# A change to a kernel

A Trainium2 kernel in raw Bass for eight cores. Each change is traced through the code before it is run; then its result is given, and at the end why.

## The reference

~~~python
import jax, jax.numpy as jnp
from jax import lax
import numpy as np
D_MODEL = 1024
BATCH = 8
SEQ = 2048
DEPTH = 1
CHUNK = 64
N_META = 16
Q_BLOCK = 128
N_HEADS_A = 8
HEAD_DIM_A = 64
ATTN_WIDTH = N_HEADS_A * HEAD_DIM_A
KV_LATENT = 128
IDX_HEADS = 8
IDX_DIM = 32
TOPK_MAX = 256
ATTN_SCALE = HEAD_DIM_A ** -0.5
IDX_SCALE = (IDX_HEADS ** -0.5) * (IDX_DIM ** -0.5)
POOL_WINDOWS = (2, 4, 8, 16)
POOL_WIDTH = 512
POOL_GROUP = POOL_WIDTH // len(POOL_WINDOWS)
IN_SIZES = (ATTN_WIDTH, KV_LATENT, IDX_HEADS * IDX_DIM, IDX_DIM, IDX_HEADS, POOL_WIDTH, 2 * D_MODEL)
IN_WIDTH = sum(IN_SIZES)
N_GROUPS = 4
EXPERTS_PER_GROUP = 8
TOP_E = 2
EXPERT_HIDDEN = 256
EPS = 1e-6
kernel_name = 'hybrid_dsa_pool_hmoe_stream_block'
def _rmsnorm(x, g):
    xf = x.astype(jnp.float32)
    y = xf * lax.rsqrt(jnp.mean(xf * xf, axis=-1, keepdims=True) + EPS)
    return (y * g.astype(jnp.float32)).astype(x.dtype)
def _chunk_ids(n):
    p = jnp.arange(n, dtype=jnp.int32)
    return jnp.where(p < N_META, 0, 1 + (p - N_META) // CHUNK)
def _sparse_attention(q_abs, iq, iw, c, ik, w_uv, k_top):
    B, T, _ = c.shape
    nb = -(-T // Q_BLOCK)
    pad = nb * Q_BLOCK - T
    key_chunk = _chunk_ids(T)
    q_chunk = _chunk_ids(nb * Q_BLOCK).reshape(nb, Q_BLOCK)
    def to_blocks(a):
        a = jnp.pad(a, [(0, 0), (0, pad)] + [(0, 0)] * (a.ndim - 2))
        return jnp.moveaxis(a.reshape((B, nb, Q_BLOCK) + a.shape[2:]), 1, 0)
    def block(args):
        qa, qi, qw, qc = args
        admissible = key_chunk[None, :] <= qc[:, None]
        rel = jax.nn.relu(jnp.einsum('bqhd,bsd->bqhs', qi, ik))
        score = jnp.einsum('bqhs,bqh->bqs', rel, qw)
        score = jnp.where(admissible[None], score, -jnp.inf)
        _, sel = lax.top_k(score, k_top)
        valid = key_chunk[sel] <= qc[None, :, None]
        c_sel = jax.vmap(lambda cb, ib: cb[ib])(c, sel)
        logits = jnp.einsum('bqhc,bqkc->bqhk', qa, c_sel).astype(jnp.float32) * ATTN_SCALE
        logits = jnp.where(valid[:, :, None, :], logits, -jnp.inf)
        p = jax.nn.softmax(logits, axis=-1).astype(c.dtype)
        o_lat = jnp.einsum('bqhk,bqkc->bqhc', p, c_sel)
        o = jnp.einsum('bqhc,chd->bqhd', o_lat, w_uv)
        return o.reshape(B, Q_BLOCK, ATTN_WIDTH)
    out = lax.map(block, (to_blocks(q_abs), to_blocks(iq), to_blocks(iw), q_chunk))
    return jnp.moveaxis(out, 0, 1).reshape(B, nb * Q_BLOCK, ATTN_WIDTH)[:, :T]
def _multiscale_pool(v, w_pool, pool_scale):
    B, T, _ = v.shape
    G = len(POOL_WINDOWS)
    vg = v.reshape(B, T, G, POOL_GROUP).astype(jnp.float32)
    cs = jnp.concatenate([jnp.zeros((B, 1, G, POOL_GROUP), jnp.float32), jnp.cumsum(vg, axis=1)], axis=1)
    pos = jnp.arange(1, T + 1, dtype=jnp.float32)
    outs = []
    for g, w in enumerate(POOL_WINDOWS):
        csg = cs[:, :, g]
        lower = jnp.concatenate([jnp.zeros((B, w - 1, POOL_GROUP), jnp.float32), csg[:, :T - w + 1]], axis=1)
        mean = (csg[:, 1:] - lower) / jnp.minimum(pos, float(w))[None, :, None]
        outs.append(mean - vg[:, :, g])
    d = jnp.stack(outs, axis=2).astype(v.dtype)
    y = jnp.einsum('btgc,gcd->btgd', d, w_pool).reshape(B, T, POOL_WIDTH)
    return y * pool_scale
def _hier_moe(u, w_gr, b_gr, w_er, b_er, w_gate, w_up, w_down):
    B, T, D = u.shape
    uf = u.reshape(B * T, D)
    g_logits = (uf @ w_gr).astype(jnp.float32) + b_gr.astype(jnp.float32)
    g_probs = jax.nn.softmax(g_logits, axis=-1)
    g_sel = jnp.argmax(g_logits, axis=-1)
    p_g = jnp.take_along_axis(g_probs, g_sel[:, None], axis=1)[:, 0]
    e_logits = jnp.einsum('nd,dge->nge', uf, w_er).astype(jnp.float32) + b_er.astype(jnp.float32)
    e_sel = jnp.take_along_axis(e_logits, g_sel[:, None, None], axis=1)[:, 0]
    top_v, top_i = lax.top_k(e_sel, TOP_E)
    p_e = jax.nn.softmax(top_v, axis=-1)
    within = jnp.sum(jax.nn.one_hot(top_i, EXPERTS_PER_GROUP, dtype=jnp.float32) * p_e[..., None], axis=1)
    gate = (jax.nn.one_hot(g_sel, N_GROUPS, dtype=jnp.float32)[:, :, None]
            * within[:, None, :] * p_g[:, None, None]).astype(u.dtype)
    y = jnp.zeros_like(uf)
    for g in range(N_GROUPS):
        hg = jax.nn.silu(jnp.einsum('nd,edf->nef', uf, w_gate[g])) * jnp.einsum('nd,edf->nef', uf, w_up[g])
        y = y + jnp.einsum('nef,efd->nd', hg * gate[:, g, :, None], w_down[g])
    return y.reshape(B, T, D)
def setup_inputs(seed: int = 0) -> dict:
    key = jax.random.key(seed)
    ks = jax.random.split(key, 21)
    f32 = jnp.float32
    D, L = D_MODEL, DEPTH
    nrm = lambda k, shape, fan: jax.random.normal(k, shape, f32) * (fan ** -0.5)
    gain = lambda k, shape: 1.0 + 0.02 * jax.random.normal(k, shape, f32)
    return {
        'x': jax.random.normal(ks[0], (BATCH, SEQ, D), f32),
        'meta_tokens': jax.random.normal(ks[1], (N_META, D), f32),
        'norm1_g': gain(ks[2], (L, D)),
        'w_in': nrm(ks[3], (L, D, IN_WIDTH), D),
        'kv_norm_g': gain(ks[4], (L, KV_LATENT)),
        'w_uk': nrm(ks[5], (L, KV_LATENT, N_HEADS_A, HEAD_DIM_A), KV_LATENT),
        'w_uv': nrm(ks[6], (L, KV_LATENT, N_HEADS_A, HEAD_DIM_A), KV_LATENT),
        'w_pool': nrm(ks[7], (L, len(POOL_WINDOWS), POOL_GROUP, POOL_GROUP), POOL_GROUP),
        'pool_scale': gain(ks[8], (L, POOL_WIDTH)),
        'w_branch_attn': nrm(ks[9], (L, ATTN_WIDTH, D), ATTN_WIDTH),
        'w_branch_pool': nrm(ks[10], (L, POOL_WIDTH, D), POOL_WIDTH),
        'w_out': nrm(ks[11], (L, D, D), D),
        'norm2_g': gain(ks[12], (L, D)),
        'w_group_router': nrm(ks[13], (L, D, N_GROUPS), D),
        'b_group_router': 0.01 * jax.random.normal(ks[14], (L, N_GROUPS), f32),
        'w_expert_router': nrm(ks[15], (L, D, N_GROUPS, EXPERTS_PER_GROUP), D),
        'b_expert_router': 0.01 * jax.random.normal(ks[16], (L, N_GROUPS, EXPERTS_PER_GROUP), f32),
        'w_expert_gate': nrm(ks[17], (L, N_GROUPS, EXPERTS_PER_GROUP, D, EXPERT_HIDDEN), D),
        'w_expert_up': nrm(ks[18], (L, N_GROUPS, EXPERTS_PER_GROUP, D, EXPERT_HIDDEN), D),
        'w_expert_down': nrm(ks[19], (L, N_GROUPS, EXPERTS_PER_GROUP, EXPERT_HIDDEN, D), EXPERT_HIDDEN),
        'final_norm_g': gain(ks[20], (D,)),
    }
def reference(x, meta_tokens, norm1_g, w_in, kv_norm_g, w_uk, w_uv, w_pool, pool_scale,
              w_branch_attn, w_branch_pool, w_out, norm2_g, w_group_router, b_group_router,
              w_expert_router, b_expert_router, w_expert_gate, w_expert_up, w_expert_down,
              final_norm_g):
    B, S, D = x.shape
    k_top = min(TOPK_MAX, S // 4)
    meta = jnp.broadcast_to(meta_tokens.astype(x.dtype)[None], (B, N_META, D))
    h = jnp.concatenate([meta, x], axis=1)
    T = S + N_META
    split_at = [int(v) for v in np.cumsum(IN_SIZES)[:-1]]
    for l in range(DEPTH):
        u = _rmsnorm(h, norm1_g[l])
        q, c, iq, ik, iw, pv, gates = jnp.split(u @ w_in[l], split_at, axis=-1)
        q = q.reshape(B, T, N_HEADS_A, HEAD_DIM_A)
        c = _rmsnorm(c, kv_norm_g[l])
        q_abs = jnp.einsum('bthd,chd->bthc', q, w_uk[l])
        iq = iq.reshape(B, T, IDX_HEADS, IDX_DIM)
        iw = iw * IDX_SCALE
        attn = _sparse_attention(q_abs, iq, iw, c, ik, w_uv[l], k_top)
        pool = _multiscale_pool(pv, w_pool[l], pool_scale[l])
        g_attn, g_pool = jnp.split(jax.nn.sigmoid(gates), 2, axis=-1)
        merged = g_attn * (attn @ w_branch_attn[l]) + g_pool * (pool @ w_branch_pool[l])
        h = h + merged @ w_out[l]
        h = h + _hier_moe(_rmsnorm(h, norm2_g[l]), w_group_router[l], b_group_router[l],
                          w_expert_router[l], b_expert_router[l], w_expert_gate[l],
                          w_expert_up[l], w_expert_down[l])
    return _rmsnorm(h, final_norm_g)[:, N_META:]
~~~

## The kernel

This version passes the check below. Parts that the changes do not touch are left out, as marked.

~~~python
import math
from contextlib import ExitStack
import numpy as np
import concourse.bass as bass
import concourse.mybir as mybir
from concourse.bass_utils import run_bass_kernel_spmd
F32 = mybir.dt.float32
BF16 = mybir.dt.bfloat16
ALU = mybir.AluOpType
AF = mybir.ActivationFunctionType
AX = mybir.AxisListType
P = 128
D = 1024
KC = 8
NT = 16
TX = 2048
T = 2064
EPS = 1e-6
ATTN_SCALE = 64 ** -0.5
# ... lines 20 to 24 left out
N_EXP = 32
I32 = mybir.dt.int32
CAP = 192
FAR = 1.0e6
HW = D + 2
# ... lines 30 to 43 left out
        self.dma = dma
class Prog:
# ... lines 46 to 55 left out
    def B(self, *key):
        b = self.bufs.get(key)
        if b is None:
            b = Buf(key)
            self.bufs[key] = b
        return b
# ... lines 62 to 96 left out
    def op(self, eng, fn, reads=(), writes=()):
        ps = [b for b in reads if b.name[0] == 'psum']
        if ps:
            writes = list(writes) + [b for b in ps if b not in writes]
            reads = [b for b in reads if b.name[0] != 'psum']
        idx = len(self.ops[eng])
        tok = ('c', eng, idx)
        waits = self._resolve(eng, self._deps(reads, writes))
        self.ops[eng].append(Op(fn, waits, None))
        self._commit(tok, eng, reads, writes)
        return tok
    def dma(self, q, out, in_, reads=(), writes=(), **kw):
        return self.start_dma(q, lambda e: e.dma_start(out=out, in_=in_, **kw), reads, writes)
    def gather(self, out, table, idx, limit, reads=(), writes=()):
        return self.start_dma('pool', lambda e: e.indirect_dma_start(
            out=out, out_offset=None, in_=table, in_offset=bass.IndirectOffsetOnAxis(ap=idx, axis=0),
            bounds_check=self.limit(e, limit), oob_is_err=False), reads, writes)
    def scatter(self, table, idx, in_, limit, reads=(), writes=()):
        return self.start_dma('pool', lambda e: e.indirect_dma_start(
            out=table, out_offset=bass.IndirectOffsetOnAxis(ap=idx, axis=0), in_=in_, in_offset=None,
            bounds_check=self.limit(e, limit), oob_is_err=False), reads, writes)
# ... lines 118 to 121 left out
    def start_dma(self, q, fn, reads, writes):
# ... lines 123 to 133 left out
        self.ops[q].append(Op(fn, waits, did))
# ... lines 135 to 137 left out
    def barrier(self):
# ... lines 139 to 148 left out
        for e in ENGS:
            mine = set(t for t in toks if not (t[0] == 'c' and t[1] == e and e == 'pe'))
            waits = self._resolve(e, mine)
            if waits:
                self.ops[e].append(Op(None, waits, None))
    def branch_on(self, flag, deps):
        for e in ENGS:
            waits = self._resolve(e, self._deps(deps, ()))
            self.ops[e].append(Op(None, waits, None))
# ... lines 158 to 164 left out
        self.first = ({e: self.ops[e][self.cut[e]:] for e in ENGS}, self.dma_info)
# ... lines 166 to 225 left out
def mk_ap(base, extra_off, dims):
    return bass.AP(base.tensor, base.offset + extra_off, dims)
def pstep(ap):
    return ap.ap[0][0]
def build(debug=None):
# ... lines 231 to 234 left out
    def din(name, shape):
        return nc.dram_tensor(name, list(shape), F32, kind="ExternalInput").ap()
# ... lines 237 to 265 left out
    hrow_d = nc.dram_tensor("h_rows", [TX, HW], F32, kind="Internal").ap()
    out_d = nc.dram_tensor("out", [TX, D], F32, kind="ExternalOutput").ap()
    dbg_out = {}
    pg = Prog(nc)
    B = pg.B
    with ExitStack() as es:
# ... lines 272 to 280 left out
        def carve(nm, dtype, shape):
            h, nb = arenas[nm]
            esz = 2 if dtype == BF16 else 4
            n = 1
            for s in shape[1:]:
                n *= s
            off = (cursor[nm] + 63) // 64 * 64
            assert off + n * esz <= nb, (nm, off, n * esz, nb, shape)
            cursor[nm] = off + n * esz
            hv = h if dtype == F32 else h.bitcast(dtype)
            ap = hv[0:shape[0], off // esz: off // esz + n]
            if len(shape) == 3:
                ap = ap.rearrange("p (a b) -> p a b", a=shape[1])
            elif len(shape) == 4:
                ap = ap.rearrange("p (a b c) -> p a b c", a=shape[1], b=shape[2])
            return ap
        def carve_at(nm, off, dtype, shape):
            save = cursor[nm]
            cursor[nm] = off
            ap = carve(nm, dtype, shape)
            assert (off + 63) // 64 * 64 == off
            cursor[nm] = save
            return ap
        for nm in arenas:
            reset(nm)
        banks = [es.enter_context(nc.psum_tensor("ps%d" % i, [P, 512], F32)) for i in range(8)]
        banks_bf = [b.bitcast(BF16) for b in banks]
        PB = [B('psum', i) for i in range(8)]
        uT = carve('R0', BF16, [P, KC, T])
        off_idle = (cursor['R0'] + 63) // 64 * 64
        gbc = [carve('R0', F32, [P, D]) for _ in range(2)]
# ... lines 312 to 314 left out
        junk_off = (cursor['R0'] + 63) // 64 * 64
# ... lines 316 to 404 left out
        eps_t = carve('R0', F32, [P, 1])
# ... lines 406 to 674 left out
        for x_ in range(N_EXP):
# ... lines 676 to 856 left out
            def weigh(n_):
                pg.op('dve', lambda e: e.scalar_tensor_tensor(
                    out=dds[:, n_ - 1:n_], in0=cnts[:, n_ - 1:n_], scalar=KTOP - 0.5, in1=Wc[:, n_ - 1:n_],
                    op0=ALU.is_ge, op1=ALU.mult), reads=[CNT[n_], WC[0]], writes=[DD[n_]])
# ... lines 861 to 960 left out
        def load_wg(grp, w=()):
            s_ = grp % 2
# ... lines 963 to 972 left out
        for p in range(-4, NT):
            steps = []
# ... lines 975 to 982 left out
            if p >= 0:
                g0 = first_of_p[p]
                steps = [(0.95, ('D', g)) for g in range(g0, g0 + 2 * (ordr[p] + 2))]
# ... lines 986 to 1004 left out
            acc, done = 0.0, 0
# ... lines 1006 to 1008 left out
            for n, (w, (kind, what)) in enumerate(body):
                if kind == 'S':
                    what()
                else:
# ... lines 1013 to 1016 left out
                    if attend_values(what):
                        pp, q = flow[what][0], flow[what][1]
# ... lines 1019 to 1026 left out
                done = max(done, upto)
# ... lines 1028 to 1038 left out
        w_out = carve('R2', BF16, [P, 8, D])
        off_wout_end = cursor['R2']
        sA = [carve('R2', F32, [P, 512]) for _ in range(2)]
        sP = [carve('R2', F32, [P, 512]) for _ in range(2)]
        run_tail = stop_after >= 5
        w_r = carve_at('R2', 12288, BF16, [P, KC, 36])
# ... lines 1045 to 1064 stand in the diff
        def load_x(t):
            j, s = walk[t], t % 8
            pg.dma('sp', xr[s], x_d[128 * j:128 * (j + 1), :], writes=[B('xr', s, 0), B('xr', s, 1)])
        if run_tail:
            for t in range(4):
                load_x(t)
            load_w(0)
# ... lines 1072 to 1131 left out
        flag = carve('R2', I32, [P, 1])
        far = carve('R2', F32, [P, 1])
        gate_all = carve('R2', F32, [P, NT, 32])
        xsel = [carve_at('R0', stats_off, BF16, [P, NT, 64]),
                carve_at('R2', cursor['R2'] - 2048, BF16, [P, NT, 64])]
        assert cursor['R2'] <= 16384
        cursor['R2'] = off_wout_end
# ... lines 1139 to 1153 stand in the diff
        sqj = carve_at('R1', 28672, BF16, [P, D])
        ohx = [carve_at('R0', off_idle + 2048 * i, F32, [P, NT, 32]) for i in range(2)]
        RT = 12288
        rconst = carve_at('R1', RT, F32, [P, 560])
        tri_bf = carve_at('R1', RT + 2240, BF16, [P, 128])
        ones_m = carve_at('R1', RT + 2496, BF16, [P, 128])
        iota_bf = carve_at('R1', RT + 2752, BF16, [P, 256])
        ovf = carve_at('R1', RT + 3264, BF16, [P, 2])
        cc = carve_at('R1', RT + 3328, F32, [P, 2, 48])
        cw = carve_at('R1', RT + 3712, F32, [P, 3, 48])
# ... lines 1164 to 1174 stand in the diff
                load_x(t)
            pg.dma('sp', rconst, croute_d, writes=[B('rconst')])
            load_w(1)
# ... lines 1178 to 1180 left out
            pg.op('pool', lambda e: e.tensor_copy(out=tri_bf, in_=rconst[:, 0:128]), reads=[B('rconst')], writes=[B('tri')])
# ... lines 1182 to 1184 left out
            def join(t):
# ... lines 1186 to 1204 left out
                pg.op('act', lambda e: e.activation(out=rstd2[:, j:j + 1], in_=ssq[:, j:j + 1], func=AF.Sqrt,
                                                    scale=1.0 / D, bias=eps_t),
                      reads=[B('ssq', j), B('eps')], writes=[B('rs', j)])
            def scale_rows(t):
                j, k, s = walk[t], t % 4, t % 8
                hb = [B('xr', s, 0), B('xr', s, 1)]
# ... lines 1211 to 1245 left out
            def rvv(n):
                a_ = rv[:, off[0]:off[0] + n]
                off[0] += n
                return a_
            gmax, gsum, pgp, m1, m2, dm, ed, den, p1, p2 = [rvv(NT) for _ in range(10)]
# ... lines 1251 to 1253 left out
            rank1, rank2, mx1, mx2 = rvv(NT), rvv(NT), rvv(NT), rvv(NT)
# ... lines 1255 to 1257 left out
            NH = NT // 2
            RVS = [B('rv', 0), B('rv', 1)]
# ... lines 1260 to 1264 left out
            def route(g):
                j0 = NH * g
                RV = B('rv', g)
                steps = []
# ... lines 1269 to 1279 left out
                    dv(lambda e: e.tensor_tensor(out=o3, in0=o3, in1=down, op=ALU.mult), [B('rconst')])
# ... lines 1281 to 1286 left out
                g4 = mk_ap(goh, 4 * j0, [[pr, 128], [4, NH], [1, 4], [0, 8]])
# ... lines 1288 to 1293 left out
                first_of(oh1, mx1, down8, 8)
                dv(lambda e: e.scalar_tensor_tensor(out=cut(esel2, 8), in0=cut(oh1, 8), scalar=-BIG, in1=cut(esel, 8),
                                                    op0=ALU.mult, op1=ALU.add))
                dv(lambda e: e.tensor_reduce(out=cut(m2, 1), in_=v3(cut(esel2, 8), 8), axis=AX.X, op=ALU.max))
                dv(lambda e: e.tensor_tensor(out=v3(cut(oh2, 8), 8), in0=v3(cut(esel2, 8), 8), in1=spread(m2, 8), op=ALU.is_ge))
                first_of(oh2, mx2, down8, 8)
                hs = slice(j0, j0 + NH)
# ... lines 1301 to 1307 stand in the diff
                                           reads=[B('ohx', 0, g), B('ohx', 1, g)], writes=[B('hot', g)]))
                c0 = 32 * j0
                rkb = banks[RKB][:, c0:c0 + 256]
                def ranks(e):
                    e.matmul(rkb, lhsT=tri_bf, rhs=hot[:, hs].rearrange("p a b -> p (a b)"), start=True, stop=False)
# ... lines 1313 to 1323 left out
                steps.append(lambda: pg.op('pe', ranks, reads=[B('tri'), B('ones_m'), B('hot', 0), B('hot', 1)] if g else
                                           [B('tri'), B('ones_m'), B('hot', 0)], writes=[PB[RKB]]))
                rk3 = rkb.rearrange("p (a b) -> p a b", a=NH)
                for k_, rk in ((0, rank1), (1, rank2)):
# ... lines 1328 to 1344 stand in the diff
                                                     reads=[B('ohx', k_, g), PB[RKB]], writes=[B('prod')]))
                    steps.append(lambda rk=rk: pg.op('dve', lambda e: e.tensor_reduce(out=cut(rk, 1), in_=prod, axis=AX.X,
                                                                                      op=ALU.add),
                                                     reads=[B('prod')], writes=[RV]))
                for n_ in range(NT):
                    j, k_ = j0 + n_ // 2, n_ % 2
# ... lines 1351 to 1365 left out
            for t in range(NT + 4):
# ... lines 1367 to 1374 left out
                if t == 4:
                    load_w(2)
                if t == 8:
                    load_w(3)
                if 3 <= t < NT + 3:
                    score_rows(t - 3)
                if t >= NH + 3:
# ... lines 1382 to 1388 stand in the diff
            def dv(fn, extra=()):
                pg.op('dve', fn, reads=[RV] + RVS + list(extra), writes=[RV] + RVS)
            dv(lambda e: e.tensor_tensor(out=mx1, in0=rank1, in1=rank2, op=ALU.max))
            dv(lambda e: e.tensor_reduce(out=rmax[:, 0:1], in_=mx1, axis=AX.X, op=ALU.max))
            pg.op('dve', lambda e: e.tensor_scalar(out=ovf[:, 0:1], in0=rmax[:, 0:1], scalar1=float(cap_test), scalar2=None,
                                                   op0=ALU.is_ge), reads=[RV], writes=[B('ovf')])
# ... lines 1395 to 1398 left out
            CW = B('cw')
            pg.op('dve', lambda e: e.tensor_copy(out=cc[:, :, 0:32], in_=la), reads=[PB[PLB]], writes=[CW])
            pg.op('dve', lambda e: e.tensor_copy(out=cc[0:64, :, 32:48], in_=lc[0:64, :, :, 0]), reads=[PB[PLC]], writes=[CW])
            pg.op('dve', lambda e: e.tensor_copy(out=cc[64:128, :, 32:48], in_=lc[64:128, :, :, 1]), reads=[PB[PLC]], writes=[CW])
            def cwop(fn, w=()):
                pg.op('dve', fn, reads=[CW], writes=[CW] + list(w))
            cwop(lambda e: e.tensor_scalar(out=cw[:, 0, :], in0=cc[:, 0, :], scalar1=0.5, scalar2=FAR,
# ... lines 1406 to 1419 stand in the diff
            pg.op('dve', lambda e: e.tensor_copy(out=flag, in_=banks[RTB][:, 0:1]), reads=[PB[RTB]], writes=[B('flag')])
        def probs():
            pg.op('act', lambda e: e.activation(out=gex, in_=gex, func=AF.Exp), reads=[RV] + RVS, writes=[RV] + RVS)
            dv(lambda e: e.tensor_reduce(out=gsum, in_=v3(gex, 4), axis=AX.X, op=ALU.add))
            dv(lambda e: e.reciprocal(out=pgp, in_=gsum))
            dv(lambda e: e.tensor_tensor(out=dm, in0=m2, in1=m1, op=ALU.subtract))
            pg.op('act', lambda e: e.activation(out=ed, in_=dm, func=AF.Exp), reads=[RV] + RVS, writes=[RV] + RVS)
            dv(lambda e: e.tensor_scalar(out=den, in0=ed, scalar1=1.0, scalar2=None, op0=ALU.add))
            dv(lambda e: e.reciprocal(out=p1, in_=den))
            dv(lambda e: e.tensor_tensor(out=p2, in0=ed, in1=p1, op=ALU.mult))
            dv(lambda e: e.tensor_tensor(out=p1, in0=p1, in1=pgp, op=ALU.mult))
            dv(lambda e: e.tensor_tensor(out=p2, in0=p2, in1=pgp, op=ALU.mult))
        n_exp = N_EXP
        urows = [B('u_row', j) for j in range(NT)]
# ... lines 1434 to 1477 stand in the diff
        hidm = [carve_at('R0', 29184 + 768 * i, BF16, [P, 2, CAP]) for i in range(3)]
        silm = [carve_at('R0', 24576 + 1536 * i, F32, [P, 2 * CAP]) for i in range(3)]
        xTm = [carve_at('R3', 3072 * i, BF16, [P, KC, CAP]) for i in range(4)]
        early = [B('xn2', k) for k in range(4)]
        def turn(i):
            for q in range(3):
                bk = nxt('mtp', [0, 1])
                xq = xg[i % 2][q]
                def tps(e, bk=bk, xq=xq):
                    last = None
                    for kc in range(KC):
                        last = e.transpose(out=banks_bf[bk][:, kc * 128:(kc + 1) * 128],
                                           in_=xq.rearrange("t (p k) -> t k p", k=KC)[:, kc, :], identity=ident_bf)
                    return last
                pg.op('pe', tps, reads=[B('xg', i % 2, q), B('ident_bf')], writes=[PB[bk]])
                src = banks_bf[bk][:, 0:1024].rearrange("p (a b) -> p a b", a=KC)
                dst = [xTm[(2 * i + s) % 4] for s in range(2)]
                al = late_r3 if i < 2 else []
                if q < 2:
                    pg.op('act', lambda e, src=src, d=dst[q]: e.copy(out=d[:, :, 0:128], in_=src),
                          reads=[PB[bk]], writes=[B('xTm', (2 * i + q) % 4, 0)] + al)
                else:
                    for s in range(2):
                        pg.op('dve', lambda e, src=src, d=dst[s], s=s: e.tensor_copy(
                            out=d[:, :, 128:192], in_=src[:, :, 64 * s:64 * s + 64]),
                            reads=[PB[bk]], writes=[B('xTm', (2 * i + s) % 4, 1)] + al)
        def expand(x_):
# ... lines 1505 to 1507 left out
            for bk, base in ((bG, 0), (bU, 2048)):
                def mm(e, bk=bk, base=base):
                    last = None
                    for fh in range(2):
                        for kc in range(KC):
                            c_ = base + 256 * kc + 128 * fh
# ... lines 1514 to 1516 left out
                pg.op('pe', mm, reads=[B('wgu', x_ % NWB), B('xTm', x_ % 4, 0), B('xTm', x_ % 4, 1)], writes=[PB[bk]])
            si, hi = x_ % 3, x_ % 3
            pg.op('act', lambda e: e.activation(out=silm[si], in_=banks[bG][:, 0:2 * CAP], func=AF.Silu),
                  reads=[PB[bG]], writes=[B('silm', si)] + (early if x_ < 3 else []))
# ... lines 1521 to 1564 stand in the diff
                        for f in range(2):
                            last = e.matmul(banks[bk][lo:hi_, 0:512], lhsT=hd[:, f, t0:t1_],
                                            rhs=w[:, 4096 + 1024 * f + 512 * hh:4096 + 1024 * f + 512 * (hh + 1)],
# ... lines 1568 to 1608 stand in the diff
        rowb = [carve_at('R0', xt_off + 2048 * i, BF16, [P, D]) for i in range(4)]
        hacc = carve_at('R1', 0, F32, [P, NT, D])
        for j in range(NT):
            pg.dma('sp', hacc[:, j, :], hrow_d[128 * j:128 * (j + 1), 0:D], reads=[B('h_row', j)],
                   writes=[B('hacc', j, 0), B('hacc', j, 1)])
        for j in range(NT):
# ... lines 1615 to 1621 left out
                                       in_=rowb[k].rearrange("t (p k) -> t k p", k=KC)[:, kc, :], identity=ident_bf)
                return last
            pg.op('pe', tpr, reads=[B('rowb', k), B('ident_bf')], writes=[PB[bk]])
# ... lines 1625 to 1630 stand in the diff
        wpg4 = mk_ap(t1, 0, [[pr, 128], [8, NT], [0, 4], [1, 8]])
        gout = gate_all.rearrange("p a (g e) -> p a g e", g=4)
        pg.op('dve', lambda e: e.tensor_tensor(out=gout, in0=goh4, in1=wpg4, op=ALU.mult),
              reads=[RV] + RVS, writes=[B('gate', j) for j in range(NT)])
        reset('R3')
        n_exp = debug.get('n_exp', N_EXP if stop_after >= 6 else 0)
# ... lines 1637 to 1641 left out
        def load_gu(e_):
            s = e_ % 2
            al = (lambda q: [B('R3a')]) if e_ < 2 else (lambda q: [])
# ... lines 1645 to 1691 left out
        for t_ in range(G_ + LAG if n_exp > 0 else 0):
# ... lines 1693 to 1698 left out
            if u_ >= 0:
                e2, m_ = u_ // 8, u_ % 8
# ... lines 1701 to 1704 left out
        if run_tail:
            pg.dma('sp', gbc[0], gf_d.partition_broadcast(128), writes=[B('gbc', 0)])
            for j in range(NT):
                hb = [B('hacc', j, 0), B('hacc', j, 1)]
                pg.op('act', lambda e, j=j: e.activation(out=junkbf[:, 0:D], in_=hacc[:, j, :], func=AF.Square,
                                                         accum_out=ssq[:, j:j + 1]),
# ... lines 1711 to 1715 left out
            for j in range(NT):
                hb = [B('hacc', j, 0), B('hacc', j, 1)]
# ... lines 1718 to 1768 left out
        w_out=f(inputs['w_out']).reshape(D, D),
# ... lines 1770 to 1789 left out
~~~

## The check

Each version is built for the chip and then run in the instruction-level simulator with its race detector on. The run must end, and the outputs must be finite and agree with the reference within bounds. A version can fail by a data race, a semaphore race, a deadlock, NaN or inf, wrong values, a read of memory that it has not written, or a refusal by the build. The simulator fills memory that was never written with NaN and refuses most reads of bytes that still belong to an earlier tile.

## Change 1, to the kernel above

~~~diff
--- before.py
+++ after.py
@@ -1045,20 +1045,17 @@
         rbias = carve_at('R2', 12864, F32, [P, 36])
         xr = [carve_at('R1', 32768 + 4096 * ((i + 4) % 8), F32, [P, D]) for i in range(8)]
         walk = list(range(NT))
-        w_offs = [('R2', 0), ('R0', 0), ('R0', 12288), ('R1', 0), ('R2', 16384), ('R1', 12288)]
+        w_offs = [('R2', 0), ('R0', 0), ('R0', 12288), ('R1', 0)]
         NWB = len(w_offs)
         wbuf = [carve_at(r_, o_, BF16, [P, 6144]) for r_, o_ in w_offs]
-        w_alias = {}
-        def expert_at(x_):
-            return 8 * (x_ % 4) + x_ // 4
         def load_gu_w(x_):
-            s, ex = x_ % NWB, expert_at(x_)
+            s, ex = x_ % NWB, x_
             pg.dma('sp', wbuf[s][:, 0:4096], wtab_d[ex, :, 0:4096], reads=[B('wtab', ex, q) for q in range(2)],
-                   writes=[B('wgu', s)] + w_alias.get(x_, []))
+                   writes=[B('wgu', s)])
         def load_d_w(x_):
-            s, ex = x_ % NWB, expert_at(x_)
+            s, ex = x_ % NWB, x_
             pg.dma('sp', wbuf[s][:, 4096:6144], wtab_d[ex, :, 4096:6144], reads=[B('wtab', ex, 2)],
-                   writes=[B('wdn', s)] + w_alias.get(x_, []))
+                   writes=[B('wdn', s)])
         def load_w(x_):
             load_gu_w(x_)
             load_d_w(x_)
@@ -1139,15 +1136,13 @@
         rv = carve('R2', F32, [P, 1700])
         lg_all = carve('R2', F32, [P, NT, 36])
         idx_g = carve('R2', I32, [P, 48])
-        idx_h = carve('R2', I32, [P, 48])
-        idx_o = carve('R2', I32, [P, 48])
+        idx_0 = carve('R2', I32, [P, 48])
+        idx_1 = carve('R2', I32, [P, 48])
         cursor['R3'] = 33088
-        sec = carve('R3', F32, [P, 48])
         kk = carve('R3', F32, [P, 48])
         nk = carve('R3', F32, [P, 48])
         pp = carve('R3', F32, [P, NT, 2])
         sq3 = carve('R3', F32, [P, 48])
-        gk = carve('R3', F32, [P, 48])
         xn2 = [carve_at('R0', 24576 + 2048 * i, BF16, [P, D]) for i in range(4)]
         uTs = [carve_at('R1', 24576 + 2048 * i, BF16, [P, KC, 128]) for i in range(2)]
         t32 = carve_at('R0', junk_off, F32, [P, D])
@@ -1164,11 +1159,8 @@
         hot = carve_at('R1', RT + 4288, BF16, [P, NT, 32])
         rsel = [carve_at('R1', RT + 5312 + 512 * i, BF16, [P, 256]) for i in range(8)]
         prod = carve_at('R1', RT + 9408, F32, [P, NT // 2, 32])
-        jt = carve_at('R1', RT + 10432, F32, [P, 2, NT])
         RTMP = [B('rconst'), B('tri'), B('ones_m'), B('iota'), B('ovf'), B('cw'), B('hot', 0), B('hot', 1), B('prod')] + \
-            [B('rsel', i) for i in range(8)] + [B('jt', k_, g) for k_ in range(2) for g in range(2)]
-        w_alias[4] = [B('w_out')]
-        w_alias[5] = RTMP
+            [B('rsel', i) for i in range(8)]
         if run_tail:
             pg.dma('sp', gbc[1], g2_d.partition_broadcast(128), writes=[B('gbc', 1)])
             for t in range(4, 8):
@@ -1301,7 +1293,7 @@
                 for k_, oh in ((0, oh1), (1, oh2)):
                     ob4 = mk_ap(oh, 8 * j0, [[pr, 128], [8, NH], [0, 4], [1, 8]])
                     steps.append(lambda k_=k_, ob4=ob4: pg.op('dve', lambda e: e.tensor_tensor(
-                        out=ohx[k_][:, hs].rearrange("p a (e g) -> p a g e", g=4), in0=g4, in1=ob4, op=ALU.mult),
+                        out=ohx[k_][:, hs].rearrange("p a (g e) -> p a g e", g=4), in0=g4, in1=ob4, op=ALU.mult),
                         reads=[RV], writes=[B('ohx', k_, g)]))
                 steps.append(lambda: pg.op('dve', lambda e: e.tensor_tensor(out=hot[:, hs], in0=ohx[0][:, hs],
                                                                             in1=ohx[1][:, hs], op=ALU.add),
@@ -1328,17 +1320,10 @@
                     steps.append(lambda k_=k_: pg.op('dve', lambda e: e.tensor_tensor(
                         out=xsel[k_][:, hs, 0:32], in0=ohx[k_][:, hs], in1=mk_ap(rconst, 416, [[pstep(rconst), 128], [0, NH], [0, 32]]),
                         op=ALU.mult), reads=[B('ohx', k_, g), B('rconst')], writes=[B('xsel', k_, g, 0)]))
-                    jrow = rconst[:, 384 + 16 * k_ + j0:384 + 16 * k_ + j0 + NH]
-                    jk = mk_ap(jt, NT * k_ + j0, [[pstep(jt), 128], [1, NH], [0, 32]])
-                    steps.append(lambda k_=k_: pg.op('dve', lambda e: e.tensor_tensor(
-                        out=jt[:, k_, hs], in0=mx1[:, hs], in1=mx2[:, hs], op=ALU.is_gt if k_ else ALU.is_lt),
-                        reads=[RV], writes=[B('jt', k_, g)]))
-                    steps.append(lambda k_=k_, jrow=jrow: pg.op('dve', lambda e: e.scalar_tensor_tensor(
-                        out=jt[:, k_, hs], in0=jt[:, k_, hs], scalar=32.0, in1=jrow, op0=ALU.mult, op1=ALU.add),
-                        reads=[B('rconst'), B('jt', k_, g)], writes=[B('jt', k_, g)]))
-                    steps.append(lambda k_=k_, jk=jk: pg.op('dve', lambda e: e.tensor_tensor(
-                        out=xsel[k_][:, hs, 32:64], in0=ohx[k_][:, hs], in1=jk, op=ALU.mult),
-                        reads=[B('ohx', k_, g), B('jt', k_, g)], writes=[B('xsel', k_, g, 1)]))
+                    jrow = mk_ap(rconst, 384 + 16 * k_ + j0, [[pstep(rconst), 128], [1, NH], [0, 32]])
+                    steps.append(lambda k_=k_, jrow=jrow: pg.op('dve', lambda e: e.tensor_tensor(
+                        out=xsel[k_][:, hs, 32:64], in0=ohx[k_][:, hs], in1=jrow, op=ALU.mult),
+                        reads=[B('ohx', k_, g), B('rconst')], writes=[B('xsel', k_, g, 1)]))
                 for k_, rk in ((0, rank1), (1, rank2)):
                     steps.append(lambda k_=k_: pg.op('dve', lambda e: e.tensor_tensor(out=prod, in0=ohx[k_][:, hs], in1=rk3,
                                                                                       op=ALU.mult),
@@ -1382,7 +1367,6 @@
                     for _ in range(6):
                         if first_half:
                             first_half.pop(0)()
-            load_w(4)
             for f in first_half + route(1):
                 f()
             RV = B('rvx')
@@ -1406,14 +1390,9 @@
                                            op0=ALU.is_lt, op1=ALU.mult))
             cwop(lambda e: e.scalar_tensor_tensor(out=cw[:, 1, :], in0=cc[:, 1, :], scalar=128.0, in1=cc[:, 0, :],
                                                   op0=ALU.mult, op1=ALU.add))
-            cwop(lambda e: e.tensor_scalar(out=sec, in0=cc[:, 1, :], scalar1=31.5, scalar2=None, op0=ALU.is_ge), [B('sec')])
-            cwop(lambda e: e.scalar_tensor_tensor(out=cc[:, 1, :], in0=sec, scalar=-32.0, in1=cc[:, 1, :],
-                                                  op0=ALU.mult, op1=ALU.add))
-            cwop(lambda e: e.scalar_tensor_tensor(out=cw[:, 1, :], in0=sec, scalar=-4096.0, in1=cw[:, 1, :],
-                                                  op0=ALU.mult, op1=ALU.add))
-            cwop(lambda e: e.tensor_scalar(out=kk, in0=cc[:, 1, :], scalar1=15.5, scalar2=None, op0=ALU.is_ge), [B('kk')])
             cwop(lambda e: e.scalar_tensor_tensor(out=cw[:, 2, :], in0=cw[:, 1, :], scalar=-1.0, in1=cw[:, 0, :],
                                                   op0=ALU.add, op1=ALU.add))
+            cwop(lambda e: e.tensor_scalar(out=kk, in0=cc[:, 1, :], scalar1=15.5, scalar2=None, op0=ALU.is_ge), [B('kk')])
             cwop(lambda e: e.scalar_tensor_tensor(out=cw[:, 2, :], in0=kk, scalar=-2048.0, in1=cw[:, 2, :],
                                                   op0=ALU.mult, op1=ALU.add))
             cwop(lambda e: e.tensor_copy(out=idx_g, in_=cw[:, 2, :]), [B('idx_g')])
@@ -1434,44 +1413,28 @@
         hrows = [B('h_row', j) for j in range(NT)]
         xrs = [B('xr', s_, hh) for s_ in range(8) for hh in range(2)]
         late_r3 = [B('R3a')]
-        hr = [carve_at('R1', 32768 + 4160 * i, F32, [P, HW]) for i in range(7)]
-        hr += [carve_at('R3', 12288 + 4160 * i, F32, [P, HW]) for i in range(5)]
-        ob = [carve_at('R1', 24576, F32, [P, D]), carve_at('R1', 28672, F32, [P, D]), t32,
-              carve_at('R2', 28672, F32, [P, D]), gbc[1]]
-        ob_alias = [[B('uTs', 0), B('uTs', 1)], [B('sqj')], [B('t32')], [B('w_out')], [B('gbc', 1)]]
+        hr = [carve_at('R3', 12288 + 4160 * i, F32, [P, HW]) for i in range(5)] + [carve_at('R0', junk_off, F32, [P, HW])]
+        yo = [carve_at('R2', 16384 + 4096 * i, F32, [P, D]) for i in range(3)]
+        ysb = [carve_at('R1', 32768 + 4096 * i, F32, [P, D]) for i in range(8)]
+        ysb += [carve_at('R1', 12288 + 4096 * i, F32, [P, D]) for i in range(5)]
+        ysb += [carve_at('R2', 28672, F32, [P, D]), gbc[1]]
+        ysb_alias = [[B('xr', (s_ + 4) % 8, hh) for hh in range(2)] for s_ in range(8)] + [RTMP] * 3
+        ysb_alias += [[B('uTs', 0), B('uTs', 1)], [B('sqj')], [B('w_out')], [B('gbc', 1)]]
         def pull(i):
             for q, col in ((0, 2 * i), (1, 2 * i + 1), (2, 32 + i)):
                 pg.gather(xg[i % 2][q], urow_d, idx_g[:, col:col + 1], TX - 1,
                           reads=[B('idx_g')] + urows, writes=[B('xg', i % 2, q)])
-        def pull_h(i):
-            for q, col in ((0, 2 * i), (1, 2 * i + 1), (2, 32 + i)):
-                n = 3 * (i % 4) + q
-                al = [] if i > 3 else xrs if n < 7 else late_r3
-                pg.gather(hr[n], hrow_d, idx_g[:, col:col + 1], TX - 1,
-                          reads=[B('idx_g'), B('pp_row')] + hrows + [B('h_upd', i % 2, q_) for q_ in range(3)],
-                          writes=[B('hr', n, 0), B('hr', n, 1)] + al)
         if run_tail:
             pull(0)
             pull(1)
-            CW2 = [CW, B('sec')]
-            pg.op('dve', lambda e: e.scalar_tensor_tensor(out=cw[:, 0, :], in0=sec, scalar=FAR, in1=cw[:, 2, :],
-                                                          op0=ALU.mult, op1=ALU.add), reads=CW2, writes=[CW])
-            pg.op('dve', lambda e: e.tensor_copy(out=idx_h, in_=cw[:, 0, :]), reads=[CW], writes=[B('idx_h')])
-            pg.op('dve', lambda e: e.tensor_scalar(out=nk, in0=sec, scalar1=-FAR, scalar2=FAR, op0=ALU.mult, op1=ALU.add),
-                  reads=[B('sec')], writes=[B('nk')])
+            pg.op('dve', lambda e: e.scalar_tensor_tensor(out=cw[:, 0, :], in0=kk, scalar=FAR, in1=cw[:, 2, :],
+                                                          op0=ALU.mult, op1=ALU.add), reads=[CW, B('kk')], writes=[CW])
+            pg.op('dve', lambda e: e.tensor_copy(out=idx_0, in_=cw[:, 0, :]), reads=[CW], writes=[B('idx_0')])
+            pg.op('dve', lambda e: e.tensor_scalar(out=nk, in0=kk, scalar1=-FAR, scalar2=FAR, op0=ALU.mult, op1=ALU.add),
+                  reads=[B('kk')], writes=[B('nk')])
             pg.op('dve', lambda e: e.tensor_tensor(out=cw[:, 1, :], in0=nk, in1=cw[:, 2, :], op=ALU.add),
                   reads=[CW, B('nk')], writes=[CW])
-            pg.op('dve', lambda e: e.tensor_copy(out=idx_o, in_=cw[:, 1, :]), reads=[CW], writes=[B('idx_o')])
-            pg.op('dve', lambda e: e.tensor_scalar(out=nk, in0=kk, scalar1=-1.0, scalar2=1.0, op0=ALU.mult, op1=ALU.add),
-                  reads=[B('kk'), B('nk')], writes=[B('nk')])
-            probs()
-            for k_, pw in ((0, p1), (1, p2)):
-                pg.op('dve', lambda e, k_=k_, pw=pw: e.tensor_copy(out=pp[:, :, k_], in_=pw), reads=[RV] + RVS,
-                      writes=[B('pp', k_)])
-            pg.dma('sp', hrow_d.rearrange("(j p) d -> p j d", p=128)[:, :, D:D + 2], pp, reads=[B('pp', 0), B('pp', 1)],
-                   writes=[B('pp_row')], allow_slow_non_contiguous=True)
-            load_w(5)
-            pull_h(0)
+            pg.op('dve', lambda e: e.tensor_copy(out=idx_1, in_=cw[:, 1, :]), reads=[CW], writes=[B('idx_1')])
         pg.branch_on(flag[0:1, 0:1], [B('flag')])
         pg.dma('sp', gbc[0], gf_d.partition_broadcast(128),
                writes=[B('gbc', 0)] + [B('ohx', k_, g) for k_ in range(2) for g in range(2)])
@@ -1521,44 +1484,18 @@
             pg.op('dve', lambda e: e.tensor_tensor(
                 out=hidm[hi].rearrange("p a b -> p (a b)"), in0=silm[si], in1=banks[bU][:, 0:2 * CAP], op=ALU.mult),
                 reads=[B('silm', si), PB[bU]], writes=[B('hidm', hi)] + (early if x_ < 3 else []))
-        obc = [0]
-        def spread_out(n, col, o):
-            pg.op('dve', lambda e: e.reciprocal(out=sq3[:, col:col + 1], in_=sq3[:, col:col + 1]),
-                  reads=[B('sq3', col)], writes=[B('sq3', col)])
-            pg.op('dve', lambda e: e.scalar_tensor_tensor(
-                out=ob[o], in0=hr[n][:, 0:D], scalar=sq3[:, col:col + 1], in1=gbc[0], op0=ALU.mult, op1=ALU.mult),
-                reads=[B('hr', n, 0), B('hr', n, 1), B('sq3', col), B('gbc', 0)], writes=[B('ob', o)])
-            pg.scatter(out_d, idx_o[:, col:col + 1], ob[o], TX - 1, reads=[B('idx_o'), B('ob', o)], writes=[B('out', col)])
-        def settle(n, col, q, i):
-            o = obc[0] % 5
-            first = ob_alias[o] if obc[0] < 5 else []
-            obc[0] += 1
-            hb = [B('hr', n, 0), B('hr', n, 1)]
-            pg.op('act', lambda e: e.activation(out=ob[o], in_=hr[n][:, 0:D], func=AF.Square,
-                                                accum_out=sq3[:, col:col + 1]),
-                  reads=hb, writes=[B('ob', o), B('sq3', col)] + first)
-            pg.scatter(hrow_d, idx_h[:, col:col + 1], hr[n], TX - 1, reads=[B('idx_h')] + hb,
-                       writes=[B('h_upd', i % 2, q)])
-            return (n, col, o)
-        def weigh(n, col):
-            hb = [B('hr', n, 0), B('hr', n, 1)]
-            pg.op('dve', lambda e: e.tensor_scalar(out=gk[:, col:col + 1], in0=hr[n][:, D + 1:D + 2], scalar1=kk[:, col:col + 1],
-                                                   scalar2=None, op0=ALU.mult), reads=hb + [B('kk')], writes=[B('gk', col)])
-            pg.op('dve', lambda e: e.scalar_tensor_tensor(
-                out=gk[:, col:col + 1], in0=hr[n][:, D:D + 1], scalar=nk[:, col:col + 1], in1=gk[:, col:col + 1],
-                op0=ALU.mult, op1=ALU.add), reads=hb + [B('nk'), B('gk', col)], writes=[B('gk', col)])
         def project(x_):
             w, hd = wbuf[x_ % NWB], hidm[x_ % 3]
             i = x_ // 2
             p0 = 64 * (x_ % 2)
-            done = []
             for sub in range(2):
-                n = 3 * (i % 4) + (x_ % 2 if sub == 0 else 2)
+                q = x_ % 2 if sub == 0 else 2
+                n = 3 * (i % 5) + q
                 col = x_ if sub == 0 else 32 + i
                 lo, hi_ = (0, 128) if sub == 0 else (p0, p0 + 64)
                 t0, t1_ = (0, 128) if sub == 0 else (128, 192)
-                if sub == 0 or x_ % 2 == 0:
-                    weigh(n, col)
+                part = 2 if sub == 0 else x_ % 2
+                al = ysb_alias[n] if i < 5 else []
                 for hh in range(2):
                     bk = nxt('my', [6, 7])
                     def mm(e, bk=bk, hh=hh, lo=lo, hi_=hi_, t0=t0, t1_=t1_):
@@ -1568,41 +1505,89 @@
                                             start=(f == 0), stop=(f == 1))
                         return last
                     pg.op('pe', mm, reads=[B('hidm', x_ % 3), B('wdn', x_ % NWB)], writes=[PB[bk]])
-                    pg.op('dve', lambda e, bk=bk, hh=hh, n=n, col=col, lo=lo, hi_=hi_: e.scalar_tensor_tensor(
-                        out=hr[n][lo:hi_, 512 * hh:512 * (hh + 1)], in0=banks[bk][lo:hi_, 0:512],
-                        scalar=gk[lo:hi_, col:col + 1], in1=hr[n][lo:hi_, 512 * hh:512 * (hh + 1)],
-                        op0=ALU.mult, op1=ALU.add),
-                        reads=[PB[bk], B('gk', col), B('hr', n, hh)], writes=[B('hr', n, hh)])
+                    dst = ysb[n][lo:hi_, 512 * hh:512 * (hh + 1)]
+                    yb = B('ysb', n, part, hh)
+                    if hh == 0 or sub == 1:
+                        pg.op('act', lambda e, bk=bk, dst=dst, lo=lo, hi_=hi_: e.copy(out=dst, in_=banks[bk][lo:hi_, 0:512]),
+                              reads=[PB[bk]], writes=[yb] + al)
+                    else:
+                        pg.op('dve', lambda e, bk=bk, dst=dst, lo=lo, hi_=hi_: e.tensor_copy(out=dst, in_=banks[bk][lo:hi_, 0:512]),
+                              reads=[PB[bk]], writes=[yb] + al)
                 if sub == 0 or x_ % 2 == 1:
-                    done.append(settle(n, col, x_ % 2 if sub == 0 else 2, i))
-            return done
+                    pg.scatter(out_d, idx_1[:, col:col + 1], ysb[n], TX - 1, reads=[B('idx_1')] + ybufs(n, q),
+                               writes=[B('y_row', col)])
+        def ybufs(n, q):
+            return [B('ysb', n, pt, hh) for pt in ((2,) if q < 2 else (0, 1)) for hh in range(2)]
+        def cols(i):
+            return ((0, 2 * i), (1, 2 * i + 1), (2, 32 + i))
+        def fetch(i):
+            g = i // 4
+            ready = [B('y_row', c_) for c_ in list(range(8 * g, 8 * g + 8)) + list(range(32 + 4 * g, 36 + 4 * g))]
+            for q, col in cols(i):
+                n = 3 * (i % 2) + q
+                pg.gather(hr[n], hrow_d, idx_0[:, col:col + 1], TX - 1, reads=[B('idx_0'), B('pp_row')] + hrows,
+                          writes=[B('hr', n)] + ([B('t32')] if i == 1 and n == 5 else []))
+            for q, col in cols(i):
+                pg.gather(yo[q], out_d, idx_0[:, col:col + 1], TX - 1, reads=[B('idx_0')] + ready,
+                          writes=[B('yo', q)])
+        def combine(i):
+            for q, col in cols(i):
+                n, m_ = 3 * (i % 2) + q, 3 * (i % 5) + q
+                for src, pc, rb in ((ysb[m_], 0, ybufs(m_, q)), (yo[q], 1, [B('yo', q)])):
+                    pg.op('dve', lambda e, src=src, pc=pc, n=n: e.scalar_tensor_tensor(
+                        out=hr[n][:, 0:D], in0=src, scalar=hr[n][:, D + pc:D + pc + 1], in1=hr[n][:, 0:D],
+                        op0=ALU.mult, op1=ALU.add), reads=rb + [B('hr', n)], writes=[B('hr', n)])
+                pg.op('act', lambda e, n=n, col=col, q=q: e.activation(
+                    out=yo[q], in_=hr[n][:, 0:D], func=AF.Square, accum_out=sq3[:, col:col + 1]),
+                    reads=[B('hr', n)], writes=[B('yo', q), B('sq3', col)])
+        def finish_rows(i):
+            for q, col in cols(i):
+                pg.op('act', lambda e, col=col: e.activation(out=sq3[:, col:col + 1], in_=sq3[:, col:col + 1], func=AF.Sqrt,
+                                                             scale=1.0 / D, bias=eps_t),
+                      reads=[B('sq3', col), B('eps')], writes=[B('sq3', col)])
+            for q, col in cols(i):
+                n = 3 * (i % 2) + q
+                pg.op('dve', lambda e, col=col: e.reciprocal(out=sq3[:, col:col + 1], in_=sq3[:, col:col + 1]),
+                      reads=[B('sq3', col)], writes=[B('sq3', col)])
+                pg.op('dve', lambda e, n=n, col=col: e.scalar_tensor_tensor(
+                    out=hr[n][:, 0:D], in0=hr[n][:, 0:D], scalar=sq3[:, col:col + 1], in1=gbc[0], op0=ALU.mult, op1=ALU.mult),
+                    reads=[B('hr', n), B('sq3', col), B('gbc', 0)], writes=[B('hr', n)])
+                pg.scatter(out_d, idx_0[:, col:col + 1], hr[n][:, 0:D], TX - 1, reads=[B('idx_0'), B('hr', n)],
+                           writes=[B('out', col)])
         turn(0)
-        owed = []
-        for x_ in range(N_EXP + 2):
+        for x_ in range(N_EXP + 12):
+            m, odd = x_ // 2, x_ % 2
+            if x_ == 3:
+                for n in range(5):
+                    pg.op('pool', lambda e, n=n: e.memset(hr[n], 0.0), writes=[B('hr', n)] + late_r3)
+                for q in range(3):
+                    pg.op('pool', lambda e, q=q: e.memset(yo[q], 0.0), writes=[B('yo', q), B('w_out')])
+            if x_ == 2:
+                probs()
+                for k_, pw in ((0, p1), (1, p2)):
+                    pg.op('dve', lambda e, k_=k_, pw=pw: e.tensor_copy(out=pp[:, :, k_], in_=pw), reads=[RV] + RVS,
+                          writes=[B('pp', k_)])
+                pg.dma('act', hrow_d.rearrange("(j p) d -> p j d", p=128)[:, :, D:D + 2], pp, reads=[B('pp', 0), B('pp', 1)],
+                       writes=[B('pp_row')], allow_slow_non_contiguous=True)
             if x_ < N_EXP:
                 expand(x_)
                 if x_ + NWB < N_EXP:
                     load_gu_w(x_ + NWB)
-            if x_ % 2 == 0 and x_ // 2 + 1 < N_EXP // 2:
-                turn(x_ // 2 + 1)
-                if x_ // 2 + 2 < N_EXP // 2:
-                    pull(x_ // 2 + 2)
-            fresh = []
+            if not odd and m + 1 < N_EXP // 2:
+                turn(m + 1)
+                if m + 2 < N_EXP // 2:
+                    pull(m + 2)
             if 0 < x_ <= N_EXP:
-                fresh = project(x_ - 1)
+                project(x_ - 1)
                 if x_ - 1 + NWB < N_EXP:
                     load_d_w(x_ - 1 + NWB)
-            if x_ % 2 == 1 and x_ // 2 + 1 < N_EXP // 2:
-                pull_h(x_ // 2 + 1)
-            owed += fresh
-            if x_ % 2 == 0 or x_ > N_EXP - 1:
-                for n, col, o in owed:
-                    pg.op('act', lambda e, col=col: e.activation(out=sq3[:, col:col + 1], in_=sq3[:, col:col + 1], func=AF.Sqrt,
-                                                                 scale=1.0 / D, bias=eps_t),
-                          reads=[B('sq3', col), B('eps')], writes=[B('sq3', col)])
-                for a_ in owed:
-                    spread_out(*a_)
-                owed = []
+            c_ = m - 4
+            if not odd and 0 <= c_ - 1 < 16:
+                combine(c_ - 1)
+            if odd and 0 <= c_ - 1 < 16:
+                finish_rows(c_ - 1)
+            if odd and 0 <= c_ < 16:
+                fetch(c_)
         pg.barrier()
         pg.second()
         pg.barrier()
@@ -1625,6 +1610,7 @@
             pg.op('act', lambda e, bk=bk, j=j: e.copy(
                 out=uT[:, :, 16 + 128 * j:16 + 128 * (j + 1)],
                 in_=banks_bf[bk][:, 0:1024].rearrange("p (a b) -> p a b", a=KC)), reads=[PB[bk]], writes=[B('uT', j)])
+        probs()
         dv(lambda e: e.tensor_tensor(out=v3(t1, 8), in0=v3(oh1, 8), in1=bc_last(p1, 8), op=ALU.mult))
         dv(lambda e: e.tensor_tensor(out=v3(t2, 8), in0=v3(oh2, 8), in1=bc_last(p2, 8), op=ALU.mult))
         dv(lambda e: e.tensor_tensor(out=t1, in0=t1, in1=t2, op=ALU.add))
~~~

### Trace

1. Hunks in order.
- H1: `w_offs` drops to four slots, so `NWB` = 4. `w_alias` and `expert_at` go, and experts load in plain order.
- H2: `idx_h`, `idx_o` become `idx_0`, `idx_1`; `sec` and `gk` go.
- H3: `jt` goes; `RTMP` shrinks.
- H4: the `ohx` column order becomes `(g e)`.
- H5: `xsel[..., 32:64]` takes `jrow` straight from `rconst`.
- H6: `load_w(4)` goes.
- H7: the `sec` arithmetic goes; `kk` is computed later.
- H8: new `hr` (5 in R3, 1 at `junk_off`), `yo` (R2 16384 + 4096q), `ysb` (15 buffers). `pull_h`, the early `probs()`, the `pp` store and `load_w(5)` go.
- H9: `project` copies PSUM into `ysb` and scatters to `out_d` by `idx_1`. New `fetch`, `combine`, `finish_rows`; memsets at `x_ == 3`; `probs()` and the `pp` store at `x_ == 2`; the loop runs 44 trips.
- H10: `probs()` in the second branch.

2. Routing. With `(g e)`, column 8g+e is expert `ex = x_`, which matches H1. `cc[:, 1, :]` holds j + 16k, so `kk` = k. `cw[:, 2]` = 128(j+16k) + `cc0` − 1 + `cw0` − 2048k, and `cw0` is FAR for an empty slot. `idx_0` adds FAR where k = 1, and `idx_1` adds FAR where k = 0. `kk` is written before its first use. Out-of-range indices meet `bounds_check` with `oob_is_err=False`.

3. Groups. Pair i holds experts 2i and 2i+1 in columns 2i, 2i+1 and 32+i. Both experts of a token lie in one group g, which is pairs 4g to 4g+3. `ready` names columns 8g..8g+7 and 32+4g..35+4g, exactly those scatters.

4. Schedule. `project(x)` is issued at trip x+1, `fetch(c)` at trip 2c+9, `combine(c)` at 2c+10 and `finish_rows(c)` at 2c+11.
- The last scatter of group g is `project(8g+7)` at trip 8g+8. `fetch(4g)` falls at 8g+9, so every `ready` buffer has its writer.
- Pair c+5 reuses the `ysb` set of c through `project(2c+10)` at trip 2c+11, after `combine(c)` at 2c+10, under the same names.
- At trip 2c+11 `finish_rows(c)` precedes `fetch(c+1)`. `hr` alternates by `i % 2`, and `yo[q]` is chained by name.
- The last trip is 43 and `finish_rows(15)` falls at 41, so all 16 pairs finish.

5. Weights. `load_gu_w(x_+4)` follows `expand(x_)`, and `load_d_w` follows `project`, on the same slot names. Experts 0 to 3 come from `load_w(0..3)`. The count closes with four slots.

6. `ysb` aliases.
- n = 0..7 sits at R1 32768 + 4096n. `xr[i]` sits at offset (i+4)%8, so `xr[(n+4)%8]` is the right alias.
- n = 8..10 covers R1 12288–24576, the `RT` region, aliased by `RTMP`. After the `idx_1` copy nothing reads `cw`, and `RTMP` holds `B('cw')`.
- n = 11 is `uTs`, n = 12 is `sqj`, n = 13 is R2 28672 under `w_out`, n = 14 is `gbc[1]`. These are four of the five addresses and aliases of the old `ob`.
- `al` applies for `i < 5`, which covers all 15 first uses.

7. Does the second branch run `probs()` twice? It is traced twice, once per branch, and one branch executes. `gex` therefore takes Exp once at run time.

8. Are rows that a gather skips defined? `hr[0..4]` and `yo` are memset at trip 3. `hr[5]` is not. It is `[P, HW]` fp32, 1026 × 4 = 4104 bytes at `junk_off`. `t32` at the same offset is `[P, D]`, 4096 bytes. The alias `B('t32')` orders the first gather at i = 1, n = 5. Columns D and D+1 are 8 bytes past `t32`. `xsel[0]` at `stats_off` or a junk tile may lie there, but the carves after `junk_off` are left out, so the owner of those bytes cannot be named.

9. Consequence for `hr[5]`. It serves q = 2, the overflow column for ranks 128 to 191. An expert averages 4096/32 = 128 slots, so most rows there are empty or have k = 1, and they are skipped. `combine` reads `hr[5][:, D + pc]` on all 128 partitions. Those rows are dropped by the `idx_0` scatter, so they cannot reach `out`. What remains is a read of 8 bytes per partition that only an unseen carve could have written.

10. Do skipped rows grow? A stale `hr` row is renormalised by `finish_rows` on each use, and in `hr[0..4]` its weights in columns D and D+1 stay at earlier probabilities or 0. `yo[q]` is overwritten with Square of `hr`, and a skipped row feeds that back at the next `combine`: hr ← hr + p0·ysb + p1·yo. `yo` is reused by every pair and is not renormalised.

11. Running that recurrence. The square compounds only while partition r of column q is skipped at consecutive pairs and the `hr` row holds a nonzero p1. Each slot is k = 1 about half the time, and in q = 2 it is mostly empty. With y ← (h + p·y)², |h| near 3 and p near 0.2, the sequence is 9, 23, 58, 213, 2·10³, 2·10⁵, 10⁹, 6·10¹⁶, 10³², then inf. About ten consecutive skips suffice after both parity buffers hold nonzero weights. For q = 0 and 1 that has odds near 2⁻¹⁰ per start, over 256 rows and a few starts, and it needs large enough p. For q = 2, a row needs nonzero weights in both `hr[2]` and `hr[5]`, as one early hit in each gives, and then long emptiness, which ranks slightly above 128 give. With p near 0.1, |h| above 2.5 still diverges, only more slowly. Overflow within 16 pairs is plausible, but confined to dropped rows. Whether the simulator stops on such an inf, the Trainium skill does not say.

12. DRAM ordering on `out_d`. The y scatter writes the rows with k = 1 under `B('y_row', col)`. The `yo` gather of pair i reads its own k = 0 rows after `ready`. The final scatter overwrites those same rows, ordered through gather → `combine` → `finish_rows`. Each token has one k = 0 slot and one k = 1 slot, both in one group, so the actual rows of accesses that no name orders never collide. By name, however, `B('out', col)` is unordered with the gathers of the next pair and with y scatters of later groups. The passing code's `out` scatters are likewise unordered across columns on disjoint rows, and disjointness is what closes it here.

13. `ysb` partial writes. For q = 2 the halves 0:64 and 64:128 come from experts 2i and 2i+1, and the scatter reads all four `ybufs`. PSUM banks 6 and 7 are read under `PB[bk]` as exclusive. The `pp` store on the ACT queue is a plain fp32 copy; `fetch` waits on `pp_row`. The `late_r3` alias and the `w_out` alias sit on the memsets.

14. Weighing. No fault is certain on the printed lines. The ordering closes by name in steps 4 to 6. Step 8 rests on an unseen carve, and the explicit `t32` alias covers the visible overlap. Step 11 is a possible inf in rows that never reach the output. The riskiest new access is the `yo` gather from `out_d`, closed by `reads=[B('idx_0')] + ready`. The forecast is a pass, with NaN or inf on the way as the next most likely result.

Verdict before the run: it passes the check (chance of passing: 52 in 100).

### Result

The version produced NaN or inf.

~~~text
NonfiniteError: dt.float32@R3_set+5152:[[8704, 128], [1, 1024]]_acted has 4 nonfinite elements, 0.0030517578125%
~~~

## Trying a fix

Step 11 found it. Element 5152 is byte 20608 = 12288 + 2·4160, `hr[2]`; four of 131072 results of its Square overflow. `out=yo[q]` seeds the recurrence in skipped rows. The Square needs scratch that no later sum reads; `ysb[m_]` is spent and is fully rewritten.

~~~diff
--- before.py
+++ after.py
@@ -1538,7 +1538,7 @@
                         out=hr[n][:, 0:D], in0=src, scalar=hr[n][:, D + pc:D + pc + 1], in1=hr[n][:, 0:D],
                         op0=ALU.mult, op1=ALU.add), reads=rb + [B('hr', n)], writes=[B('hr', n)])
-                pg.op('act', lambda e, n=n, col=col, q=q: e.activation(
-                    out=yo[q], in_=hr[n][:, 0:D], func=AF.Square, accum_out=sq3[:, col:col + 1]),
-                    reads=[B('hr', n)], writes=[B('yo', q), B('sq3', col)])
+                pg.op('act', lambda e, n=n, col=col, m_=m_: e.activation(
+                    out=ysb[m_], in_=hr[n][:, 0:D], func=AF.Square, accum_out=sq3[:, col:col + 1]),
+                    reads=[B('hr', n)], writes=ybufs(m_, q) + [B('sq3', col)])
         def finish_rows(i):
             for q, col in cols(i):
~~~

A skipped row of `yo` now keeps zero or an earlier projection, and `hr` is renormalised between uses, so nothing compounds. `ybufs(m_, q)` orders the Square after the y scatter and the first sum, and before the projection of pair i + 5, which rewrites all 128 partitions. No space is added. The last columns of `hr[5]` and the unordered `out_d` accesses of different pairs remain the risks. Chance of passing: 77 in 100.

The patched version passed the check.

The run confirms that moving the Square out of `yo[q]` is enough for the check; the patched version was not run on a chip. It cures the fault for the check: the squares no longer return through skipped rows. The one edited call serves all three values of `q`. It gives up no part of the change, and adds only the Square's place among the accesses of a spent `ysb[m_]`. `hr[5]` still has no memset; the run does not show what its last two columns hold.

## Why change 1 failed

The rule comes from the code: where squares fed back through skipped rows can compound to overflow, an activation's unwanted output must not be left in a buffer that a bounds-checked gather refills only in part and a later sum reads on all 128 partitions. Before the change, `settle` squared into `ob[o]`, which `spread_out` overwrote in full before the scatter read it.

By the code a chip's output would be unharmed: the `idx_0` scatter drops these rows, and a later hit refills both `hr` and `yo` (not run).

On a chip. Only the checker objects to this; by the code and the pages no harm to the result on a chip follows (not run).

The trace in hindsight. Steps 10 and 11 found the fault, and the sequence to inf at the tenth term recounts correctly. Step 14 gave them too little weight: "Step 11 is a possible inf in rows that never reach the output" is sound by the code, but it was no ground to forecast a pass, because the check lists NaN or inf as a failure apart from wrong values and step 11 had left open whether the simulator stops there.

Step 11 also held "|h| near 3" throughout. `finish_rows` renormalises a row dominated by a few squared elements, which raises those elements, up to √1024 = 32 times the gain for one alone, and can shorten the run of skips needed. Its bound of 2.5 at p near 0.1 holds only where h and p have the same sign, though it is stated for |h|.

The second suspicion, in steps 8 and 9, was `hr[5]` without a memset. The patched version has the same lines and passed, so it did not trip the check; the owner of those 8 bytes is not printed.

To carry over. When an activation's unwanted output is written into a buffer that a bounds-checked gather refills only in part, check whether the skipped rows are read back in a later trip. If they compound, count an overflow there as a failure of this check even when a scatter drops those rows.
